# A change to a kernel

A Trainium2 kernel in raw Bass. Each change is traced through the code before it is run; then its result is given, and at the end why.

## The inputs

From the reference program:

~~~python
D_MODEL = 1024
BATCH = 1
SEQ = 256
DEPTH = 1
D_SSM = D_MODEL // 2
SSM_GROUP = 16
N_SSM_GROUPS = D_SSM // SSM_GROUP
SSM_STATE = 64
DT_MIN = 1e-3
DT_MAX = 1e-1
N_HEADS = 8
N_KV_HEADS = 2
HEAD_DIM = 64
D_ATTN = N_HEADS * HEAD_DIM
D_KV = N_KV_HEADS * HEAD_DIM
IDX_HEADS = 16
IDX_DIM = 64
TOPK = 256
Q_BLOCK = 128
ROPE_THETA = 10000.0
N_EXPERTS = 32
TOP_K_EXPERTS = 4
D_EXPERT = D_MODEL
SWIGLU_LIMIT = 7.0
SWIGLU_ALPHA = 1.702
RMS_EPS = 1e-5
NEG = -1e30
N_BRANCHES = 2
IN_SPLITS = (D_SSM, D_ATTN, D_KV, D_KV, IDX_HEADS * IDX_DIM, IDX_DIM, IDX_HEADS, D_MODEL, D_MODEL)
D_IN = sum(IN_SPLITS)
IN_OFFSETS = tuple(sum(IN_SPLITS[:i + 1]) for i in range(len(IN_SPLITS) - 1))
kernel_name = "hybrid_s5_dsa_moe_block"
~~~

The reference program's inputs, by name, type and shape:

~~~text
x: float32 [1, 256, 1024]
norm1_g: float32 [1, 1024]
w_in: float32 [1, 1024, 4432]
b_gate: float32 [1, 2, 1024]
ssm_lam_re: float32 [1, 32, 64]
ssm_lam_im: float32 [1, 32, 64]
ssm_log_dt: float32 [1, 32]
ssm_b_re: float32 [1, 32, 64, 16]
ssm_b_im: float32 [1, 32, 64, 16]
ssm_c_re: float32 [1, 32, 16, 64]
ssm_c_im: float32 [1, 32, 16, 64]
ssm_d: float32 [1, 32, 16]
w_glu: float32 [1, 512, 512]
b_glu: float32 [1, 512]
w_proj_ssm: float32 [1, 512, 1024]
w_proj_attn: float32 [1, 512, 1024]
w_out: float32 [1, 1024, 1024]
norm2_g: float32 [1, 1024]
w_router: float32 [1, 1024, 32]
b_router: float32 [1, 32]
w_moe_in: float32 [1, 32, 1024, 2048]
b_moe_in: float32 [1, 32, 2048]
w_moe_out: float32 [1, 32, 1024, 1024]
b_moe_out: float32 [1, 32, 1024]
norm_f_g: float32 [1024]
~~~

## The kernel

This version passes the check below. Parts that the changes do not touch are left out, as marked.

~~~python
import math
from contextlib import ExitStack
import numpy as np
import concourse.bass as bass
from concourse import mybir
P = 128
T = 256
TT = T // P
D = 1024
KD = D // P
DS = 512
KS = DS // P
G, PS, H = 32, 64, 16
NCH = G * PS // P
NH, NKV, HD = 8, 2, 64
IH, ID = 16, 64
NSEL = min(256, T // 4)
NE, TOPE, F = 32, 4, 1024
KF = F // P
LIMIT, ALPHA = 7.0, 1.702
EPS = 1e-5
NEG = -1e30
GONE = -3e38
FAR = 1024.0
SLOTS = 64
PASSES = T // SLOTS
NX = 7
LEAD = 4
TWO_PI = 2.0 * math.pi
C_U, C_Q, C_K, C_V, C_QI, C_KI, C_WI, C_GS, C_GA, C_END = 0, 512, 1024, 1152, 1280, 2304, 2368, 2384, 3408, 4432
TOK = [(C_QI + 221 * n, min(221, C_GS - C_QI - 221 * n)) for n in range(5)] \
    + [(C_K, 256), (C_Q, 256), (C_Q + 256, 256)]
NTOK = C_GS - C_Q
TB_ID, TB_COS, TB_SIN, TB_SLOT, TB_EXP, TB_TRI, TB_ONE, TB_CAUSAL, TB_END = \
    [int(v) for v in np.cumsum([0, P, TT * 64, TT * 32, SLOTS, NE, P, P, TT * T])]
def constant_tables():
# ... lines 37 to 42 left out
    for tt in range(TT):
# ... lines 44 to 53 left out
JOBS = (["X0", "X1", "X2", "X3", "U0", "U1", "T0", "T1", "T2", "T3", "T4", "T5", "T6", "T7"]
# ... lines 55 to 58 left out
JOB = {name: n for n, name in enumerate(JOBS)}
CHUNKS = (["U0", "U1"] + [f"T{n}" for n in range(8)] + [f"S{n}" for n in range(4)] + ["A0", "GLU", "A1", "A2", "A3"]
          + ["PS0", "PS1", "PA0", "PA1"] + [f"W{n}" for n in range(4)])
CHUNK = {name: n for n, name in enumerate(CHUNKS)}
NSLOT = 4
SLOT = {name: n % NSLOT for n, name in enumerate(CHUNKS)}
def loads_until(name):
    return CHUNK[name] // NSLOT + 1
def before(name):
    return CHUNKS[CHUNK[name] - NSLOT]
def build(nc, io, out):
    fp32, i32, u32 = mybir.dt.float32, mybir.dt.int32, mybir.dt.uint32
    ALU, ACT, AX = mybir.AluOpType, mybir.ActivationFunctionType, mybir.AxisListType
    with ExitStack() as ctx:
        def sb(name, shape, dt=fp32):
            return ctx.enter_context(nc.sbuf_tensor(name, shape, dt))
        def sem(name):
            return ctx.enter_context(nc.semaphore(name))
        SW = 2048
        NW_IN, NW_OUT = KD, KF // 2
        NW = NW_IN + NW_OUT
        ring = sb("ring", [P, NW * SW])
        def early(at, *dims):
            n = int(np.prod(dims))
            v = ring[:, at:at + n]
            if len(dims) == 2:
                v = v.rearrange("p (a b) -> p a b", a=dims[0])
            return v
# ... lines 87 to 97 left out
        table = sb("table", [P, TB_END])
        x = sb("x", [P, TT, D])
        xs = sb("xs", [P, TT, D])
        x_t = sb("x_t", [P, KD, T])
# ... lines 102 to 109 left out
        par = sb("par", [P, 24, NCH])
        stat = sb("stat", [P, 64])
        w_rout = sb("w_rout", [P, KD, NE])
        b_rout = sb("b_rout", [P, NE])
        late = sb("late", [P, 7840])
        flag = sb("flag", [1, 1], i32)
        ident = table[:, TB_ID:TB_ID + P]
        cos_t = table[:, TB_COS:TB_COS + TT * 64].rearrange("p (t d) -> p t d", t=TT)
        sin_t = table[:, TB_SIN:TB_SIN + TT * 32].rearrange("p (t d) -> p t d", t=TT)
        tables_256 = table[:, TB_ID:TB_ID + 2 * P]
        slot_no = table[:, TB_SLOT:TB_SLOT + SLOTS]
        exp_no = table[:, TB_EXP:TB_EXP + NE]
        tri = table[:, TB_TRI:TB_TRI + P]
        ones = table[:, TB_ONE:TB_ONE + P]
        causal = table[:, TB_CAUSAL:TB_CAUSAL + TT * T].rearrange("p (t s) -> p t s", t=TT)
        V_G1, V_G2, V_BG, V_BGLU, V_D, V_LR, V_LI = 0, 8, 16, 32, 36, 40, 56
        L_RE, L_IM = vec[:, V_LR:V_LR + NCH], vec[:, V_LI:V_LI + NCH]
        ptok = late[:, 0:TT * NTOK].rearrange("p (t n) -> p t n", t=TT)
        o = TT * NTOK
# ... lines 129 to 143 left out
        def cut(at, n):
            return late[:, at:at + n]
# ... lines 146 to 152 left out
        def act_tile(k):
            return act_t[:, 2 * (k // 4) + k % 2, k // 2 % 2, :]
# ... lines 155 to 164 left out
        top8f = cut(928, TT * 8).rearrange("p (t k) -> p t k", t=TT)
        topw = cut(944, TT * 8).rearrange("p (t k) -> p t k", t=TT)
        hot4 = cut(960, TT * TOPE * NE).rearrange("p (t k e) -> p t k e", t=TT, k=TOPE)
        hot4w = cut(1216, TT * TOPE * NE).rearrange("p (t k e) -> p t k e", t=TT, k=TOPE)
        final = xs
        ps = ctx.enter_context(nc.psum_tensor("ps", [P, 8, 512], fp32))
        rot = [ps[:, 0, :], ps[:, 1, :]]
        extra = [wbuf[:, SLOT[f"W{n}"], :] for n in range(4)] \
            + [mixed[:, :, :].rearrange("p k t -> p (k t)"), cut(5792, SW),
               x_t[:, :, :].rearrange("p k t -> p (k t)")]
        gfin = ring[:, 0:D]
        ident_in, tables_in, vec_in, misc_in, bnat_in, cnat_in = [sem(n) for n in (
            "ident_in", "tables_in", "vec_in", "misc_in", "bnat_in", "cnat_in")]
        x_in = [sem(f"x_in{t}") for t in range(TT)]
        spare_ok = sem("spare_ok")
        w_slot_in = [sem(f"w_slot_in{n}") for n in range(NSLOT)]
        zeroed = sem("zeroed")
        sum_sq, root, x_norm = sem("sum_sq"), sem("root"), sem("x_norm")
        rot_done, rot_free = sem("rot_done"), sem("rot_free")
# ... lines 184 to 186 left out
        bu_done, bu_used, w_rot, scanned, x_state, y_done, y_raw_ok = [sem(n) for n in (
            "bu_done", "bu_used", "w_rot", "scanned", "x_state", "y_done", "y_raw_ok")]
# ... lines 189 to 192 left out
        logit_done, logit_used, row_max, expd, prob_ok, att_done, att_out = [sem(n) for n in (
            "logit_done", "logit_used", "row_max", "expd", "prob_ok", "att_done", "att_out")]
        gated_a = sem("gated_a")
        proj_done, mixed_ok, wout_done, x1_ok = [sem(n) for n in ("proj_done", "mixed_ok", "wout_done", "x1_ok")]
        rlogit_sb = sem("rlogit_sb")
        rlogit, top_ok, top_exp, picked_ok, placed, route_ok, flag_ok, gates_tr, gates_t_ok = [sem(n) for n in (
            "rlogit", "top_ok", "top_exp", "picked_ok", "placed", "route_ok", "flag_ok", "gates_tr",
            "gates_t_ok")]
        moe_in = [sem(f"moe_in{n}") for n in range(NW)]
        extra_in = [sem(f"extra_in{n}") for n in range(NX)]
        b_in_in, b_out_in, gfin_in = sem("b_in_in"), sem("b_out_in"), sem("gfin_in")
        chunk_used = sem("chunk_used")
        hot_ok, gathered, h_tok_ok, h_trans, h_sel_ok, chosen_ok, z_gate, z_lin, sig_ok, z_prod, act_ok, act_trans, \
            act_t_ok, y_tok_ok, gated_eq, gated_ok, gated_trans, gated_t_ok, sum_ok = [sem(n) for n in (
                "hot_ok", "gathered", "h_tok_ok", "h_trans", "h_sel_ok", "chosen_ok", "z_gate", "z_lin", "sig_ok",
                "z_prod", "act_ok", "act_trans", "act_t_ok", "y_tok_ok", "gated_eq", "gated_ok", "gated_trans",
                "gated_t_ok", "sum_ok")]
        place_ok = sem("place_ok")
        first_rstd, rstd_ok = sem("first_rstd"), sem("rstd_ok")
        first_sum_ok, under_gains = sem("first_sum_ok"), [sem(f"under_gains{t}") for t in range(TT)]
        out_ready, stored = [sem(f"out_ready{t}") for t in range(TT)], sem("stored")
        v_chain, a_chain, g_chain = sem("v_chain"), sem("a_chain"), sem("g_chain")
        w_in = io["w_in"].rearrange("(k p) n -> p k n", p=P)
        w_glu = io["w_glu"].rearrange("(k p) n -> p k n", p=P)
        w_ps = io["w_proj_ssm"].rearrange("(k p) n -> p k n", p=P)
        w_pa = io["w_proj_attn"].rearrange("(k p) n -> p k n", p=P)
        w_out = io["w_out"].rearrange("(k p) n -> p k n", p=P)
        vector_rows = [(V_G1, io["norm1_g"], 8), (V_G2, io["norm2_g"], 8), (V_BG, io["b_gate"], 16),
                       (V_BGLU, io["b_glu"], 4), (V_D, io["ssm_d"], 4), (V_LR, io["ssm_lam_re"], NCH),
# ... lines 222 to 239 left out
        def chunk_arrived(eng, name):
            eng.wait_ge(w_slot_in[SLOT[name]], 16 * loads_until(name))
        def chunk_done(name):
            if name == "GLU":
                return rot_done, JOB["GLU1"] + 1
            if name[:2] == "PS":
                return rot_done, JOB[f"PS{2 * int(name[-1]) + 1}"] + 1
            if name[:2] == "PA":
                return proj_done, 2 * (int(name[-1]) + 1)
            if name[0] == "W":
                return wout_done, int(name[1]) + 1
            return rot_done, JOB[name] + 1
        def expert_chunk(e, c):
            if c < NW_IN:
                return io["w_moe_in"][bass.ds(e, 1), c * P:(c + 1) * P, :].rearrange("o p n -> p (o n)")
            r = (c - NW_IN) * 2 * P
            return io["w_moe_out"][bass.ds(e, 1), r:r + 2 * P, :].rearrange("o (k p) n -> p (o k) n", p=P)
        def ring_slot(c):
            v = ring[:, c * SW:(c + 1) * SW]
            return v if c < NW_IN else v.rearrange("p (k n) -> p k n", k=2)
        def passes(eng, one_pass):
            one_pass(0, 0)
            eng.wait_ge(flag_ok, 1)
            most = eng.value_load(flag[0:1, 0:1], min_val=0, max_val=T)
            with eng.Fori(1, PASSES) as c:
                with eng.If(most > c * SLOTS):
                    one_pass(c, c * NE)
                eng.end_ifs()
        def split(n):
            return NCH if n < 32 else 10
        block = ctx.enter_context(nc.Block())
        @block.sync
        def _(sp):
            sp.dma_start(x[:, 0, :], io["x"][0:P, :]).then_inc(x_in[0], 16)
            for at, src, n in vector_rows:
                sp.dma_start(vec_rows[at:at + n, :], src.rearrange("(r c) -> r c", c=P)).then_inc(vec_in, 16)
            sp.dma_start(dt_pair[:, :], io["ssm_log_dt"].rearrange("(j g) -> j g", g=2)).then_inc(vec_in, 16)
            def load(name):
                if CHUNK[name] >= NSLOT:
                    sp.wait_ge(*chunk_done(before(name)))
                dst, src = chunk_view(name)
                sp.dma_start(dst, src).then_inc(w_slot_in[SLOT[name]], 16)
            load("U0")
            load("U1")
            sp.wait_ge(zeroed, 4)
            for n, name in enumerate(("ssm_b_re", "ssm_b_im")):
                src = io[name].rearrange("(j two) p h -> two p j h", two=2)
                for q in range(2):
                    dst = b_nat[n][64 * q:64 * q + 64].rearrange("p a (b two h) -> p two (a b) h", two=2, h=H)
                    sp.dma_start(dst[:, q], src[q]).then_inc(bnat_in, 16)
            for n, name in enumerate(("ssm_c_re", "ssm_c_im")):
                src = io[name].rearrange("(a b) h p -> b h a p", b=8)
                for b in range(8):
                    q = b % 2
                    sp.dma_start(c_nat[n][16 * b:16 * b + 16, :, 64 * q:64 * q + 64], src[b]).then_inc(cnat_in, 16)
            sp.dma_start(w_rout[:, :, :], io["w_router"].rearrange("(k p) e -> p k e", p=P)).then_inc(misc_in, 16)
            sp.dma_start(b_rout[:, :], io["b_router"].unsqueeze(0).to_broadcast([P, NE])).then_inc(misc_in, 16)
            for name in CHUNKS[2:CHUNK["W2"]]:
                load(name)
            sp.wait_ge(rot_free, JOB["GLU1"] + 1)
            sp.wait_ge(y_ssm_ok, 1)
            for n in range(NW_IN - 1):
                sp.dma_start(ring_slot(n), expert_chunk(0, n)).then_inc(moe_in[n], 16)
            load("W2")
            load("W3")
            sp.wait_ge(mixed_ok, 4)
            for n in range(NW_IN - 1, NW):
                sp.dma_start(ring_slot(n), expert_chunk(0, n)).then_inc(moe_in[n], 16)
            for n in range(4):
                sp.dma_start(b_in[NE * n:NE * n + NE], io["b_moe_in"][:, 512 * n:512 * n + 512]).then_inc(b_in_in, 16)
            for n in range(2):
                sp.dma_start(b_out[NE * n:NE * n + NE], io["b_moe_out"][:, 512 * n:512 * n + 512]).then_inc(
                    b_out_in, 16)
            for n, done in enumerate(((wout_done, 1), (wout_done, 2), (wout_done, 3), (wout_done, 4),
                                      (wout_done, 4), (att_done, 2), (rlogit, 1))):
                sp.wait_ge(*done)
                sp.dma_start(extra[n], expert_chunk(1, n)).then_inc(extra_in[n], 16)
            def one_pass(c, first):
                def load_chunk(e, n, odd):
                    sp.wait_ge(chunk_used, (e + first - (2 if n < NX else 1)) * NW + n + 1)
                    dst, done = (extra[n], extra_in[n]) if odd and n < NX else (ring_slot(n), moe_in[n])
                    sp.dma_start(dst, expert_chunk(e, n)).then_inc(done, 16)
                if isinstance(c, int):
                    for e in range(2, LEAD + 1):
                        for n in range(NX):
                            load_chunk(e, n, e % 2)
                        for n in range(NX, NW):
                            load_chunk(e - 1, n, (e - 1) % 2)
                    for n in range(NX, NW):
                        load_chunk(LEAD, n, 0)
                    for n in range(NW):
                        load_chunk(LEAD + 1, n, 1)
                with sp.Fori(LEAD // 2 + 1 if isinstance(c, int) else 0, NE // 2) as m:
                    for odd in range(2):
                        for n in range(NW):
                            load_chunk(2 * m + odd, n, odd)
            passes(sp, one_pass)
            sp.dma_start(gfin, io["norm_f_g"].unsqueeze(0).to_broadcast([P, D])).then_inc(gfin_in, 16)
            for t in range(TT):
                sp.wait_ge(out_ready[t], 1)
                sp.dma_start(out[t * P:(t + 1) * P, :], final[:, t, :]).then_inc(stored, 16)
            sp.wait_ge(stored, 16 * TT)
        @block.gpsimd
        def _(gp):
            chain = [0]
            def link(ins):
                chain[0] += 1
                ins.then_inc(g_chain, 1)
                gp.wait_ge(g_chain, chain[0])
            gp.memset(stat[:, 60:61], 1.0).then_inc(spare_ok, 1)
            for v in b_nat + c_nat + b_t + [k_t]:
# ... lines 351 to 367 left out
            def rope(c, heads, job, parts=None):
# ... lines 369 to 374 left out
                sn = sin_t.unsqueeze(2).to_broadcast([P, TT, heads, 32])
                gp.wait_ge(rot_free, JOB[job] + 1)
                gp.tensor_tensor(a, src, cb, ALU.mult)
                gp.tensor_tensor(b[:, :, :, 0:32], src[:, :, :, 32:64], sn, ALU.mult)
# ... lines 379 to 383 left out
                ropes[0] += 1
                gp.wait_ge(roped, ropes[0])
            ropes = [0]
            def rotated(i):
                gp.wait_ge(scanned, 2 * i + 2)
                if i:
                    gp.wait_ge(y_done, i)
                gp.tensor_tensor(xs_re, prod_out[0], prod_out[1], ALU.subtract)
                gp.tensor_tensor(xs_im, prod_out[2], prod_out[3], ALU.add).then_inc(x_state, 1)
            gp.wait_ge(c_ready, 1)
            gp.wait_ge(tables_in, 16)
            rope(C_QI, IH, "T4")
            rotated(0)
            rope(C_K, NKV, "T5")
            rotated(1)
            gp.wait_ge(bu_done, 4)
            rope(C_KI, 1, "T4", [(slice(0, 1), ki_two[:, :, n:n + 1, :]) for n in range(2)])
            rotated(2)
            qv = ptok[:, :, 0:NH * HD].rearrange("p t (h g d) -> p g t h d", g=2, d=HD)
            rope(C_Q, NH, "T7", [(slice(4 * g, 4 * g + 4), qv[:, g]) for g in range(2)])
            rotated(3)
            gp.memset(ki_t, 0.0).then_inc(zeroed, 1)
            gp.wait_ge(att_done, 2)
            gp.memset(gated_t, 0.0).then_inc(zeroed, 1)
            gp.wait_ge(gfin_in, 16)
            gp.wait_ge(x1_ok, 6)
            gp.tensor_tensor(final[:, 0, :], x[:, 0, :], gfin, ALU.mult).then_inc(under_gains[0], 1)
        @block.scalar
        def _(ac):
            ac.dma_start(ident, io["tables"][:, TB_ID:TB_ID + P]).then_inc(ident_in, 16)
            ac.dma_start(x[:, 1, :], io["x"][P:2 * P, :]).then_inc(x_in[1], 16)
            ac.dma_start(table[:, TB_ID + P:], io["tables"][:, TB_ID + P:]).then_inc(tables_in, 16)
            chain = [0]
            def link(ins):
                chain[0] += 1
                ins.then_inc(a_chain, 1)
                ac.wait_ge(a_chain, chain[0])
            def squares(t):
                return ac.activation(mixed[:, 4 * t:4 * t + 4, :], x[:, t, :].rearrange("p (k s) -> p k s", k=4),
                                     ACT.Square, accum_out=stat[:, t:t + 1])
            def ready(function):
                link(ac.activation(stat[:, 61:62], stat[:, 60:61], function))
            ac.wait_ge(spare_ok, 1)
# ... lines 427 to 429 left out
            ac.wait_ge(x_in[1], 16)
            squares(1).then_inc(sum_sq, 1)
            ac.wait_ge(sum_sq, 2)
            ac.activation(stat[:, 4:6], stat[:, 2:4], ACT.Sqrt).then_inc(root, 1)
            def job(name):
                ac.wait_ge(rot_done, JOB[name] + 1)
                return rot[JOB[name] % 2]
            def norm_t(name, n, gain):
                b = job(name)
                for k in (2 * n, 2 * n + 1):
                    i = ac.activation(x_t[:, k, :], b[:, (k % 2) * T:(k % 2) * T + T], ACT.Copy,
                                      scale=vec[:, gain + k:gain + k + 1])
                i.then_inc(rot_free, 1)
# ... lines 443 to 465 left out
            def gate(letter, dst, at, n):
                b = job(f"{letter}{n}")
                for m in (2 * n, 2 * n + 1):
                    i = ac.activation(dst[:, m, :], b[:, (m % 2) * T:(m % 2) * T + T], ACT.Sigmoid,
                                      bias=vec[:, at + m:at + m + 1])
                i.then_inc(rot_free, 1)
# ... lines 472 to 498 left out
            def exponentials(t):
                w = P * (t + 1)
                ac.wait_ge(row_max, t + 1)
                for h in range(NH):
                    i = ac.activation(logit[:, h, 0:w], logit[:, h, 0:w], ACT.Exp,
                                      bias=stat[:, 8 + h:9 + h], accum_out=stat[:, 16 + h:17 + h])
                i.then_inc(expd, 1)
            def attended(t):
                for n in range(2 * (t + 1)):
                    b = job(f"P{t}_{n}")
                    ac.activation(prob_t[:, 512 * n:512 * n + 512], b, ACT.Copy).then_inc(rot_free, 1)
                ac.wait_ge(att_done, t + 1)
                ac.activation(y_att[:, :, t * P:t * P + P], ps[:, 2 + t, :].rearrange("p (k t) -> p k t", k=KS),
                              ACT.Copy).then_inc(att_out, 1)
# ... lines 513 to 531 left out
            for n in range(4):
# ... lines 533 to 540 left out
                if n:
                    norm_t(f"HX{n - 1}", n - 1, V_G2)
            ac.wait_ge(sum_sq, 4)
            ac.activation(stat[:, 4:6], stat[:, 2:4], ACT.Sqrt).then_inc(root, 1)
            norm_t("HX3", 3, V_G2)
            ac.wait_ge(rlogit, 1)
            ac.activation(rsum, ps[:, 2, 0:T], ACT.Copy).then_inc(rlogit_sb, 1)
            ready(ACT.Exp)
            ac.wait_ge(rstd_ok, 1)
            for t in range(TT):
                ac.activation(xs[:, t, :], x[:, t, :], ACT.Copy, scale=stat[:, 6 + t:7 + t]).then_inc(x_norm, 1)
            ac.wait_ge(top_ok, 1)
            ac.activation(topw[:, :, 0:TOPE], topw[:, :, 0:TOPE], ACT.Exp).then_inc(top_exp, 1)
            def one_pass(c, first):
                def gathered_rows(j):
                    ac.wait_ge(gathered, j + 1)
                    ac.activation(h_tok, ps[:, 3, :], ACT.Copy).then_inc(h_tok_ok, 1)
                def body(j, tail=False):
                    ac.wait_ge(z_gate, j + 1)
                    ac.activation(sig, gate_z, ACT.Sigmoid, scale=ALPHA).then_inc(sig_ok, 1)
                    if not tail:
                        gathered_rows(j + 1)
                    ac.wait_ge(act_trans, j + 1)
                    ac.activation(act_t, ps[:, 0, :].rearrange("p (j q s) -> p j q s", q=2, s=SLOTS),
                                  ACT.Copy).then_inc(act_t_ok, 1)
                    ac.wait_ge(chunk_used, j * NW + NW)
                    ac.activation(y_tok, ps[:, 2, :], ACT.Copy).then_inc(y_tok_ok, 1)
                gathered_rows(first)
                body(first)
                with ac.Fori(1, NE - 1) as e:
                    body(e + first)
                body(first + NE - 1, tail=True)
            passes(ac, one_pass)
            ready(ACT.Sqrt)
            for n in range(2 * TT):
                t, q = n // 2, n % 2
                ac.wait_ge(x1_ok, 4 + n + 1)
                i = ac.activation(late[:, 512 * n:512 * n + 512], x[:, t, 512 * q:512 * q + 512], ACT.Square,
                                  accum_out=stat[:, 48 + n:49 + n])
            i.then_inc(sum_sq, 1)
            ac.wait_ge(sum_sq, 6)
            ac.activation(stat[:, 4:6], stat[:, 2:4], ACT.Sqrt).then_inc(root, 1)
            ac.wait_ge(rstd_ok, 2)
            ac.wait_ge(under_gains[1], 1)
            ac.activation(final[:, 1, :], final[:, 1, :], ACT.Copy, scale=stat[:, 7:8]).then_inc(out_ready[1], 1)
        @block.vector
        def _(ve):
            chain = [0]
            def link(ins):
                chain[0] += 1
                ins.then_inc(v_chain, 1)
                ve.wait_ge(v_chain, chain[0])
            def tt(out_, a, b, op):
                return ve.tensor_tensor(out_, a, b, op)
            def rstd(n, done):
                ve.wait_ge(sum_sq, 2 * n + 1)
                ve.tensor_scalar(stat[:, 2:4], stat[:, 0:2], 1.0 / D, EPS, ALU.mult, ALU.add).then_inc(sum_sq, 1)
                ve.wait_ge(root, n + 1)
                ve.reciprocal(stat[:, 6:8], stat[:, 4:6]).then_inc(done, 1)
                ve.wait_ge(done, max(n, 1))
            rstd(0, first_rstd)
            for t in range(TT):
                ve.tensor_scalar(xs[:, t, :], x[:, t, :], stat[:, 6 + t:7 + t], None, ALU.mult).then_inc(x_norm, 1)
            ve.wait_ge(vec_in, 16 * 8)
            ve.tensor_copy(dt_rows[:, :].rearrange("j (g p) -> j g p", g=2),
# ... lines 606 to 613 left out
            DT, LRDT, MAG, ANG, RED, SIN_, HALF, COS = 0, 1, 2, 3, 4, 5, 6, 7
# ... lines 615 to 745 left out
            def choose_keys(t):
                w = P * (t + 1)
                link(tt(score[:, t, 0:w], score[:, t, 0:w], causal[:, t, 0:w], ALU.add))
                src = score[:, t, 0:w]
                dst = taken[:, t, 0:w]
                for n in range(NSEL // 8):
                    link(ve.max(stat[:, 24:32], src))
                    link(ve.match_replace(dst, stat[:, 24:32], src, GONE))
                    src = dst
                link(ve.tensor_scalar(dst, dst, GONE, -NEG, ALU.is_equal, ALU.mult))
                link(ve.tensor_scalar(dst, dst, NEG, None, ALU.add))
                link(tt(bias[:, t, 0:w], dst, causal[:, t, 0:w], ALU.min))
            def mask(t):
                w = P * (t + 1)
                ve.wait_ge(logit_done, t + 1)
                lg = ps[:, 4:8, :].rearrange("p b (h s) -> p (b h) s", s=T)[:, :, 0:w]
                if t:
                    ve.wait_ge(rot_done, JOB["P0_1"] + 1)
                link(ve.scalar_tensor_tensor(logit[:, :, 0:w], lg, HD ** -0.5,
                                             bias[:, t, 0:w].unsqueeze(1).to_broadcast([P, NH, w]),
                                             ALU.mult, ALU.add))
                ve.tensor_reduce(stat[:, 8:16], logit[:, :, 0:w], AX.X, ALU.max, negate=True).then_inc(row_max, 1)
            def probabilities(t):
                w = P * (t + 1)
                ve.wait_ge(expd, t + 1)
                link(ve.reciprocal(stat[:, 32:40], stat[:, 16:24]))
                tt(logit[:, :, 0:w], logit[:, :, 0:w],
                   stat[:, 32:40].unsqueeze(2).to_broadcast([P, NH, w]), ALU.mult).then_inc(prob_ok, 1)
# ... lines 774 to 837 left out
            def gates_out():
                ve.wait_ge(gates_tr, 1)
                link(ve.tensor_reduce(stat[0:1, 44:45], ps[0:1, 2, T:T + NE], AX.X, ALU.max))
                ve.tensor_copy(flag[:, :], stat[0:1, 44:45]).then_inc(flag_ok, 1)
                ve.tensor_copy(gates_t, ps[0:2 * NE, 2, 0:T]).then_inc(gates_t_ok, 1)
            def one_pass(c, first):
# ... lines 844 to 848 left out
                def column(v, e):
                    return v[:, :, bass.ds(e, 1)].to_broadcast([P, TT, SLOTS])
                slots = slot_no.unsqueeze(1).to_broadcast([P, TT, SLOTS])
                def choose(e):
                    tt(one_hot, slots, column(place, e), ALU.is_equal).then_inc(hot_ok, 1)
                def pick_bias(e):
                    ve.tensor_copy(chosen, ident.rearrange("p (n e) -> p n e", n=4)[:, :, bass.ds(e, 1)].to_broadcast(
                        [P, 4, SLOTS])).then_inc(chosen_ok, 1)
                def take(j):
                    ve.wait_ge(h_trans, j + 1)
                    tt(h_sel, ps[:, 3, :].rearrange("p (j q s) -> p j q s", q=2, s=SLOTS),
                       vec[:, V_G2:V_G2 + KD].rearrange("p (q j) -> p j q", q=2).unsqueeze(3).to_broadcast(
                           [P, 4, 2, SLOTS]), ALU.mult).then_inc(h_sel_ok, 1)
                def weigh(j, e):
                    for q in range(2):
                        ins = tt(gated[:, :, q], slots, column(place, e), ALU.is_equal)
                    ins.then_inc(gated_eq, 1)
                    ve.wait_ge(gated_eq, j + 1)
                    for q in range(2):
                        ins = tt(gated[:, :, q], gated[:, :, q], column(gates, e), ALU.mult)
                    ins.then_inc(gated_ok, 1)
                def body(j, e, tail=False):
                    if not tail:
                        choose(e + 1)
                    ve.wait_ge(chunk_used, j * NW + NW_IN)
                    z = ps[:, 0:2, :].rearrange("p b (c g) -> p g (b c)", g=2)
                    ve.tensor_scalar(gate_z, z[:, 0], LIMIT, None, ALU.min).then_inc(z_gate, 1)
                    ve.tensor_scalar(lin_z, z[:, 1], LIMIT, -LIMIT, ALU.min, ALU.max).then_inc(z_lin, 1)
                    ve.wait_ge(z_lin, j + 1)
                    ve.scalar_tensor_tensor(act, lin_z, 1.0, gate_z, ALU.add, ALU.mult).then_inc(z_prod, 1)
                    ve.wait_ge(z_prod, j + 1)
                    ve.wait_ge(sig_ok, j + 1)
                    tt(act, act, sig, ALU.mult).then_inc(act_ok, 1)
                    weigh(j, e)
                    if not tail:
                        pick_bias(e + 1)
                        take(j + 1)
                    ve.wait_ge(gated_trans, j + 1)
                    for q in range(2):
                        r = slice(64 * q, 64 * q + SLOTS)
                        ins = ve.tensor_copy(gated_t[r, q, :], ps[r, 1, 0:T])
                    ins.then_inc(gated_t_ok, 1)
# ... lines 891 to 897 left out
                if isinstance(c, int):
                    gates_out()
                body(first, 0)
                with ve.Fori(1, NE - 1) as e:
                    body(e + first, e)
                body(first + NE - 1, NE - 1, tail=True)
                ve.wait_ge(first_sum_ok, c + 1)
                ve.tensor_copy(stat[:, 62:63], stat[:, 60:61])
            passes(ve, one_pass)
            for n in range(2 * TT):
                t, q = n // 2, n % 2
                if n == 2:
                    ve.wait_ge(sum_ok, 1)
                part = x[:, t, 512 * q:512 * q + 512]
                tt(part, part, ps[:, 4 + n, :], ALU.add).then_inc(x1_ok, 1)
            ve.wait_ge(gfin_in, 16)
            ve.wait_ge(x1_ok, 8)
            tt(final[:, 1, :], x[:, 1, :], gfin, ALU.mult).then_inc(under_gains[1], 1)
            ve.wait_ge(sum_sq, 5)
            link(ve.tensor_reduce(stat[:, 0:2], stat[:, 48:52].rearrange("p (t n) -> p t n", t=TT), AX.X, ALU.add))
            rstd(2, rstd_ok)
            ve.wait_ge(under_gains[0], 1)
            ve.tensor_scalar(final[:, 0, :], final[:, 0, :], stat[:, 6:7], None, ALU.mult).then_inc(out_ready[0], 1)
        @block.tensor
        def _(pe):
            def job(name):
                n = JOB[name]
                if n >= 2:
                    pe.wait_ge(rot_free, n - 1)
                return rot[n % 2]
            def keep_busy(n, bank):
                for _ in range(n):
                    pe.matmul(ps[:, bank, 0:T], idle_w, idle_x, start=True, stop=True)
# ... lines 931 to 936 left out
            pe.transpose(ps[:, 7, 0:72], vec_rows[:, :], ident[0:72, 0:72])
            pe.transpose(ps[:, 7, 128:128 + NCH], dt_rows[:, :], ident[0:NCH, 0:NCH]).then_inc(small_t, 1)
            def norm_t(name, n, src):
                b = job(name)
                for k in (2 * n, 2 * n + 1):
                    for t in range(TT):
                        i = pe.transpose(b[:, (k % 2) * T + t * P:(k % 2) * T + t * P + P],
                                         src[:, t, k * P:k * P + P], ident)
                i.then_inc(rot_done, 1)
            keep_busy(1, 3)
            pe.wait_ge(x_norm, TT)
            for n in range(4):
                norm_t(f"X{n}", n, xs)
            def feature_job(name, src, kt, first_m, slot):
                b = job(name)
                for m in range(2):
                    for k in range(kt):
                        i = pe.matmul(b[:, m * T:m * T + T], slot[:, k, (first_m + m) * P:(first_m + m + 1) * P],
                                      src[:, k, :], start=(k == 0), stop=(k == kt - 1))
                i.then_inc(rot_done, 1)
# ... lines 957 to 973 left out
            def bu(i):
                if i == 0:
                    pe.wait_ge(b_ready, 1)
                    pe.wait_ge(c_ready, 1)
                    pe.wait_ge(rot_free, JOB["U1"] + 1)
                else:
                    pe.wait_ge(bu_used, i)
                for n in range(2):
                    for a in range(4):
                        ins = pe.matmul(ps[:, 4 + 2 * n + a // 2, (a % 2) * T:(a % 2) * T + T],
                                        b_t[n][:, 4 * i + a, :], u_in[:, i, :], start=True, stop=True)
                ins.then_inc(bu_done, 1)
            def y_out(i):
                pe.wait_ge(x_state, i + 1)
                for n, v in enumerate((xs_re, xs_im)):
                    for a in range(4):
                        ins = pe.matmul(ps[32 * a:32 * a + 32, 2 + i // 2, (i % 2) * T:(i % 2) * T + T],
                                        c_t[n][:, i, 32 * a:32 * a + 32], v[:, a, :], start=(n == 0), stop=(n == 1))
                ins.then_inc(y_done, 1)
            def token_job(n):
                w = TOK[n][1]
                chunk_arrived(pe, f"T{n}")
                slot = chunk_view(f"T{n}")[0]
                b = job(f"T{n}")
                for t in range(TT):
                    for k in range(KD):
                        i = pe.matmul(b[:, t * w:t * w + w], x_t[:, k, t * P:t * P + P], slot[:, k, :],
                                      start=(k == 0), stop=(k == KD - 1))
                i.then_inc(rot_done, 1)
            def gate_job(letter, n):
                chunk_arrived(pe, f"{letter}{n}")
                feature_job(f"{letter}{n}", x_t, KD, 0, chunk_view(f"{letter}{n}")[0])
# ... lines 1006 to 1023 left out
            def trans_job(name, cols_of):
                b = job(name)
                for n, c in enumerate(cols_of):
                    for t in range(TT):
                        i = pe.transpose(b[:, n * T + t * P:n * T + t * P + P], c(t), ident)
                i.then_inc(rot_done, 1)
# ... lines 1030 to 1053 left out
            def logits(t):
                w = P * (t + 1)
                if t:
                    pe.wait_ge(row_max, t)
                for h in range(NH // 2):
                    i = pe.matmul(ps[:, 4 + h, :].rearrange("p (n s) -> p n s", n=2)[:, :, 0:w],
                                  q_t[:, h, t * P:t * P + P], k_t[:, :, 0:w], start=True, stop=True)
                i.then_inc(logit_done, 1)
# ... lines 1062 to 1110 left out
            for n in range(4):
                chunk_arrived(pe, f"W{n}")
                slot = chunk_view(f"W{n}")[0]
                for t in range(TT):
                    for k in range(KD):
                        i = pe.matmul(ps[:, 4 + n, t * T:t * T + 256], mixed[:, k, t * P:t * P + P], slot[:, k, :],
                                      start=(k == 0), stop=(k == KD - 1))
                i.then_inc(wout_done, 1)
                if n:
                    pe.wait_ge(x1_ok, n)
                    norm_t(f"HX{n - 1}", n - 1, x)
            pe.wait_ge(x1_ok, 4)
            norm_t("HX3", 3, x)
            for k in range(KD):
# ... lines 1125 to 1128 left out
                if k == 6:
                    pe.wait_ge(rot_free, JOB["HX3"] + 1)
                i = pe.matmul(ps[32 * c:32 * c + 32, 2, 0:T], w_rout[:, k, :], x_t[:, k, :],
                              start=(k < 4), stop=(k >= 4))
            i.then_inc(rlogit, 1)
            pe.wait_ge(rlogit_sb, 1)
            for t in range(TT):
                i = pe.transpose(ps[:, 3, t * P:t * P + P], rsum[:, t * P:t * P + P], ident)
            i.then_inc(rlogit, 1)
            idle_w, idle_x = ident, tables_256
            keep_busy(6, 7)
            pe.wait_ge(picked_ok, 1)
            pe.matmul(ps[:, 3, 0:TT * NE], tri, picked[:, :, :].rearrange("p t e -> p (t e)"), start=True, stop=False)
            pe.matmul(ps[:, 3, NE:2 * NE], ones, picked[:, 0, :], start=False, stop=True).then_inc(placed, 1)
            def gates_turned():
                pe.wait_ge(route_ok, 1)
                for t in range(TT):
                    pe.transpose(ps[0:2 * NE, 2, t * P:t * P + P], gates_two[:, t].rearrange("p q e -> p (q e)"), ident)
                pe.matmul(ps[:, 2, T:T + NE], ones, picked[:, 0, :], start=True, stop=False)
                pe.matmul(ps[:, 2, T:T + NE], ones, picked[:, 1, :], start=False, stop=True).then_inc(gates_tr, 1)
            def one_pass(c, first):
                def gather(j):
                    pe.wait_ge(hot_ok, j + 1)
                    for t in range(TT):
                        for q in range(2):
                            i = pe.matmul(ps[64 * q:64 * q + SLOTS, 3, :], one_hot[:, t, :],
                                          xs[:, t, 512 * q:512 * q + 512], start=(t == 0), stop=(t == TT - 1))
                    i.then_inc(gathered, 1)
                def gather_t(j):
                    pe.wait_ge(h_tok_ok, j + 1)
                    for n in range(4):
                        i = pe.transpose(ps[:, 3, n * P:n * P + P], h_tok[:, n * P:n * P + P], ident)
                    i.then_inc(h_trans, 1)
                def scatter(j, done=None, start=False):
                    pe.wait_ge(y_tok_ok, j + 1)
                    for t in range(TT):
                        for q in range(2):
                            i = pe.matmul(ps[:, 4 + 2 * t + q, :], gated_t[:, q, t * P:t * P + P], y_tok,
                                          start=start, stop=False, skip_group_check=True)
                        if done is not None and t == 0:
                            i.then_inc(done, 1)
                def body(j, pair, odd, head=False, tail=False):
                    pe.wait_ge(h_sel_ok, j + 1)
                    if not head:
                        pe.wait_ge(gated_t_ok, j)
                    for k in range(KD):
                        if k >= NX:
                            pe.wait_ge(moe_in[k], 16 * j + 16)
                        elif odd:
                            pe.wait_ge(extra_in[k], 16 * pair + 16)
                        else:
                            pe.wait_ge(moe_in[k], 16 * pair + 16)
                        w = extra[k] if odd and k < NX else ring[:, k * SW:(k + 1) * SW]
                        for n in range(4):
                            r = slice(64 * (n % 2), 64 * (n % 2) + SLOTS)
                            i = pe.matmul(ps[r, n // 2, :], h_sel[:, k % 4, k // 4, :], w[:, 512 * n:512 * n + 512],
                                          start=(k == 0), stop=(k == KD - 1))
                        i.then_inc(chunk_used, 1)
                        if k == 0:
                            if head and isinstance(c, int):
                                pe.wait_ge(b_in_in, 16 * 4)
                            pe.wait_ge(chosen_ok, j + 1)
                            for n in range(4):
                                r = slice(64 * (n % 2), 64 * (n % 2) + SLOTS)
                                pe.matmul(ps[r, n // 2, :], chosen[:, n, :], b_in, start=False, stop=False)
                        if tail and isinstance(c, int) and k < 2 * TT:
                            if k == 0:
                                pe.wait_ge(gates_t_ok, 1)
                                pe.wait_ge(b_out_in, 16 * 2)
                            t, q = k // 2, k % 2
                            r = slice(NE * q, NE * q + NE)
                            pe.matmul(ps[:, 4 + k, :], gates_t[r, t * P:t * P + P], b_out[r, :], start=False,
                                      stop=False, skip_group_check=True)
                    if not head:
                        scatter(j - 1, start=isinstance(c, int) and isinstance(j, int) and j == 1)
                    if not tail:
                        gather(j + 1)
                    pe.wait_ge(act_ok, j + 1)
                    for n in range(4):
                        i = pe.transpose(ps[:, 0, n * P:n * P + P], act[:, n * P:n * P + P], ident)
                    i.then_inc(act_trans, 1)
                    pe.wait_ge(gated_ok, j + 1)
                    for t in range(TT):
                        i = pe.transpose(ps[:, 1, t * P:t * P + P], gated[:, t].rearrange("p q s -> p (q s)"), ident)
                    i.then_inc(gated_trans, 1)
                    if not tail:
                        gather_t(j + 1)
                    pe.wait_ge(act_t_ok, j + 1)
                    for k in range(KF):
                        c_ = NW_IN + k // 2
                        if k % 2 == 0:
                            pe.wait_ge(moe_in[c_], 16 * j + 16)
                        w = ring[:, c_ * SW + (k % 2) * D:c_ * SW + (k % 2) * D + D]
                        for q in range(2):
                            i = pe.matmul(ps[64 * q:64 * q + SLOTS, 2, :], act_tile(k), w[:, 512 * q:512 * q + 512],
                                          start=(k == 0), stop=(k == KF - 1))
                        if k % 2:
                            i.then_inc(chunk_used, 1)
                if isinstance(c, int):
                    pe.wait_ge(x_norm, 2 * TT)
                gather(first)
                gather_t(first)
# ... lines 1231 to 1245 left out
_INS = ["x", "norm1_g", "w_in", "b_gate", "ssm_lam_re", "ssm_lam_im", "ssm_log_dt", "ssm_b_re", "ssm_b_im",
        "ssm_c_re", "ssm_c_im", "ssm_d", "w_glu", "b_glu", "w_proj_ssm", "w_proj_attn", "w_out", "norm2_g",
        "w_router", "b_router", "w_moe_in", "b_moe_in", "w_moe_out", "b_moe_out", "norm_f_g"]
_FLAT = {"norm1_g", "b_gate", "ssm_lam_re", "ssm_lam_im", "ssm_log_dt", "ssm_d", "b_glu", "norm2_g", "b_router",
         "norm_f_g"}
def kernel(**inputs):
# ... lines 1252 to 1255 left out
    for name in _INS + ["tables"]:
# ... lines 1257 to 1265 left out
        io[name] = nc.dram_tensor(f"in_{name}", a.shape, mybir.dt.from_np(a.dtype), kind="ExternalInput").ap()
    out = nc.dram_tensor("out_0", (T, D), mybir.dt.float32, kind="ExternalOutput").ap()
# ... lines 1268 to 1271 left out
~~~

## The check

Each version is built for the chip and then run in the instruction-level simulator with its race detector on. The run must end, and the outputs must be finite and agree with the reference within bounds. A version can fail by a data race, a semaphore race, a deadlock, NaN or inf, wrong values, a read of memory that it has not written, or a refusal by the build. The simulator fills memory that was never written with NaN and refuses most reads of bytes that still belong to an earlier tile.

## Change 1, to the kernel above

~~~diff
--- before.py
+++ after.py
@@ -24,7 +24,7 @@
 FAR = 1024.0
 SLOTS = 64
 PASSES = T // SLOTS
-NX = 7
+NX = 8
 LEAD = 4
 TWO_PI = 2.0 * math.pi
 C_U, C_Q, C_K, C_V, C_QI, C_KI, C_WI, C_GS, C_GA, C_END = 0, 512, 1024, 1152, 1280, 2304, 2368, 2384, 3408, 4432
@@ -116,7 +116,6 @@
         ident = table[:, TB_ID:TB_ID + P]
         cos_t = table[:, TB_COS:TB_COS + TT * 64].rearrange("p (t d) -> p t d", t=TT)
         sin_t = table[:, TB_SIN:TB_SIN + TT * 32].rearrange("p (t d) -> p t d", t=TT)
-        tables_256 = table[:, TB_ID:TB_ID + 2 * P]
         slot_no = table[:, TB_SLOT:TB_SLOT + SLOTS]
         exp_no = table[:, TB_EXP:TB_EXP + NE]
         tri = table[:, TB_TRI:TB_TRI + P]
@@ -171,7 +170,7 @@
         rot = [ps[:, 0, :], ps[:, 1, :]]
         extra = [wbuf[:, SLOT[f"W{n}"], :] for n in range(4)] \
             + [mixed[:, :, :].rearrange("p k t -> p (k t)"), cut(5792, SW),
-               x_t[:, :, :].rearrange("p k t -> p (k t)")]
+               x_t[:, :, :].rearrange("p k t -> p (k t)"), x[:, :, :].rearrange("p t d -> p (t d)")]
         gfin = ring[:, 0:D]
         ident_in, tables_in, vec_in, misc_in, bnat_in, cnat_in = [sem(n) for n in (
             "ident_in", "tables_in", "vec_in", "misc_in", "bnat_in", "cnat_in")]
@@ -209,7 +208,7 @@
                 "gated_t_ok", "sum_ok")]
         place_ok = sem("place_ok")
         first_rstd, rstd_ok = sem("first_rstd"), sem("rstd_ok")
-        first_sum_ok, under_gains = sem("first_sum_ok"), [sem(f"under_gains{t}") for t in range(TT)]
+        sum_open, tile_ok, first_sum_ok, under_gains = sem("sum_open"), sem("tile_ok"), sem("first_sum_ok"), [sem(f"under_gains{t}") for t in range(TT)]
         out_ready, stored = [sem(f"out_ready{t}") for t in range(TT)], sem("stored")
         v_chain, a_chain, g_chain = sem("v_chain"), sem("a_chain"), sem("g_chain")
         w_in = io["w_in"].rearrange("(k p) n -> p k n", p=P)
@@ -294,25 +293,32 @@
                     sp.dma_start(c_nat[n][16 * b:16 * b + 16, :, 64 * q:64 * q + 64], src[b]).then_inc(cnat_in, 16)
             sp.dma_start(w_rout[:, :, :], io["w_router"].rearrange("(k p) e -> p k e", p=P)).then_inc(misc_in, 16)
             sp.dma_start(b_rout[:, :], io["b_router"].unsqueeze(0).to_broadcast([P, NE])).then_inc(misc_in, 16)
-            for name in CHUNKS[2:CHUNK["W2"]]:
+            def load_first(slots):
+                for n in slots:
+                    sp.dma_start(ring_slot(n), expert_chunk(0, n)).then_inc(moe_in[n], 16)
+            for name in CHUNKS[2:CHUNK["A3"]]:
+                load(name)
+            sp.wait_ge(scanned, 8)
+            load_first((0, 1, 2, 3, 6))
+            for name in CHUNKS[CHUNK["A3"]:CHUNK["W2"]]:
                 load(name)
             sp.wait_ge(rot_free, JOB["GLU1"] + 1)
             sp.wait_ge(y_ssm_ok, 1)
-            for n in range(NW_IN - 1):
-                sp.dma_start(ring_slot(n), expert_chunk(0, n)).then_inc(moe_in[n], 16)
+            load_first((4, 5))
             load("W2")
             load("W3")
             sp.wait_ge(mixed_ok, 4)
-            for n in range(NW_IN - 1, NW):
-                sp.dma_start(ring_slot(n), expert_chunk(0, n)).then_inc(moe_in[n], 16)
+            load_first(range(7, NW))
             for n in range(4):
                 sp.dma_start(b_in[NE * n:NE * n + NE], io["b_moe_in"][:, 512 * n:512 * n + 512]).then_inc(b_in_in, 16)
             for n in range(2):
                 sp.dma_start(b_out[NE * n:NE * n + NE], io["b_moe_out"][:, 512 * n:512 * n + 512]).then_inc(
                     b_out_in, 16)
             for n, done in enumerate(((wout_done, 1), (wout_done, 2), (wout_done, 3), (wout_done, 4),
-                                      (wout_done, 4), (att_done, 2), (rlogit, 1))):
+                                      (wout_done, 4), (att_done, 2), (rlogit, 1), (x_norm, 2 * TT))):
                 sp.wait_ge(*done)
+                if n == NX - 1:
+                    sp.wait_ge(sum_open, 1)
                 sp.dma_start(extra[n], expert_chunk(1, n)).then_inc(extra_in[n], 16)
             def one_pass(c, first):
                 def load_chunk(e, n, odd):
@@ -405,9 +411,6 @@
             gp.memset(ki_t, 0.0).then_inc(zeroed, 1)
             gp.wait_ge(att_done, 2)
             gp.memset(gated_t, 0.0).then_inc(zeroed, 1)
-            gp.wait_ge(gfin_in, 16)
-            gp.wait_ge(x1_ok, 6)
-            gp.tensor_tensor(final[:, 0, :], x[:, 0, :], gfin, ALU.mult).then_inc(under_gains[0], 1)
         @block.scalar
         def _(ac):
             ac.dma_start(ident, io["tables"][:, TB_ID:TB_ID + P]).then_inc(ident_in, 16)
@@ -571,11 +574,12 @@
                     body(e + first)
                 body(first + NE - 1, tail=True)
             passes(ac, one_pass)
-            ready(ACT.Sqrt)
             for n in range(2 * TT):
-                t, q = n // 2, n % 2
-                ac.wait_ge(x1_ok, 4 + n + 1)
-                i = ac.activation(late[:, 512 * n:512 * n + 512], x[:, t, 512 * q:512 * q + 512], ACT.Square,
+                if n == 2:
+                    ac.wait_ge(sum_ok, 1)
+                elif n == 0:
+                    ac.wait_ge(tile_ok, 1)
+                i = ac.activation(late[:, 512 * n:512 * n + 512], ps[:, 4 + n, :], ACT.Square,
                                   accum_out=stat[:, 48 + n:49 + n])
             i.then_inc(sum_sq, 1)
             ac.wait_ge(sum_sq, 6)
@@ -904,15 +908,13 @@
                 ve.wait_ge(first_sum_ok, c + 1)
                 ve.tensor_copy(stat[:, 62:63], stat[:, 60:61])
             passes(ve, one_pass)
-            for n in range(2 * TT):
-                t, q = n // 2, n % 2
-                if n == 2:
+            ve.tensor_copy(stat[:, 63:64], stat[:, 60:61]).then_inc(tile_ok, 1)
+            ve.wait_ge(gfin_in, 16)
+            for t in range(TT):
+                if t:
                     ve.wait_ge(sum_ok, 1)
-                part = x[:, t, 512 * q:512 * q + 512]
-                tt(part, part, ps[:, 4 + n, :], ALU.add).then_inc(x1_ok, 1)
-            ve.wait_ge(gfin_in, 16)
-            ve.wait_ge(x1_ok, 8)
-            tt(final[:, 1, :], x[:, 1, :], gfin, ALU.mult).then_inc(under_gains[1], 1)
+                ins = tt(final[:, t, :], ps[:, 4 + 2 * t:6 + 2 * t, :].rearrange("p b n -> p (b n)"), gfin, ALU.mult)
+                ins.then_inc(under_gains[t], 1)
             ve.wait_ge(sum_sq, 5)
             link(ve.tensor_reduce(stat[:, 0:2], stat[:, 48:52].rearrange("p (t n) -> p t n", t=TT), AX.X, ALU.add))
             rstd(2, rstd_ok)
@@ -1135,8 +1137,10 @@
             for t in range(TT):
                 i = pe.transpose(ps[:, 3, t * P:t * P + P], rsum[:, t * P:t * P + P], ident)
             i.then_inc(rlogit, 1)
-            idle_w, idle_x = ident, tables_256
-            keep_busy(6, 7)
+            for n in range(2 * TT):
+                i = pe.matmul(ps[:, 4 + n, :], ident, x[:, n // 2, 512 * (n % 2):512 * (n % 2) + 512], start=True,
+                              stop=False, skip_group_check=True)
+            i.then_inc(sum_open, 1)
             pe.wait_ge(picked_ok, 1)
             pe.matmul(ps[:, 3, 0:TT * NE], tri, picked[:, :, :].rearrange("p t e -> p (t e)"), start=True, stop=False)
             pe.matmul(ps[:, 3, NE:2 * NE], ones, picked[:, 0, :], start=False, stop=True).then_inc(placed, 1)
@@ -1159,12 +1163,12 @@
                     for n in range(4):
                         i = pe.transpose(ps[:, 3, n * P:n * P + P], h_tok[:, n * P:n * P + P], ident)
                     i.then_inc(h_trans, 1)
-                def scatter(j, done=None, start=False):
+                def scatter(j, done=None):
                     pe.wait_ge(y_tok_ok, j + 1)
                     for t in range(TT):
                         for q in range(2):
                             i = pe.matmul(ps[:, 4 + 2 * t + q, :], gated_t[:, q, t * P:t * P + P], y_tok,
-                                          start=start, stop=False, skip_group_check=True)
+                                          start=False, stop=False, skip_group_check=True)
                         if done is not None and t == 0:
                             i.then_inc(done, 1)
                 def body(j, pair, odd, head=False, tail=False):
@@ -1200,7 +1204,7 @@
                             pe.matmul(ps[:, 4 + k, :], gates_t[r, t * P:t * P + P], b_out[r, :], start=False,
                                       stop=False, skip_group_check=True)
                     if not head:
-                        scatter(j - 1, start=isinstance(c, int) and isinstance(j, int) and j == 1)
+                        scatter(j - 1)
                     if not tail:
                         gather(j + 1)
                     pe.wait_ge(act_ok, j + 1)
~~~

### Trace

1. Hunks in order.
 - `NX = 8`; `tables_256` is dropped; `extra[7]` is `x` flattened.
 - New semaphores `sum_open` and `tile_ok`.
 - sync: expert 0 chunks 0, 1, 2, 3, 6 load after `scanned` 8 and before `A3`; 4, 5 at the old point; 7..11 after `mixed_ok` 4. `extra[7]` loads after `x_norm` 4 and `sum_open` 1.
 - gpsimd: the final product goes.
 - scalar: squares read PSUM banks 4..7, gated by `tile_ok` and `sum_ok`; `ready(ACT.Sqrt)` goes.
 - vector: `tile_ok` copy into `stat[:, 63:64]`; residual adds go; `final` is PSUM times `gfin`.
 - tensor: `keep_busy(6, 7)` is replaced by four identity matmuls of `x` into banks 4..7; scatter always has `start=False`.

2. Ring counts with `NW=12`, `NW_IN=8`. Do the waits match the loads for slot 7? Before the pass, `moe_in[0..11]` each reach 16 and `extra_in[0..7]` each reach 16. Experts 2, 3, 4 load n=0..7; the same trips load n=8..11 of experts 1, 2, 3; then n=8..11 of 4, then all of 5, then `Fori(3, 16)` gives experts 6..31. For k=7 the tensor engine now takes `elif odd: extra_in[k], 16 * pair + 16` or `moe_in[k], 16 * pair + 16`. Expert 0: moe 16. Expert 1: extra 16. Expert 16: pair 8, moe 144, after nine even loads. Expert 31: pair 15, extra 256, after sixteen odd loads. Second-matrix chunks remain at `16 * j + 16`. They agree.

3. Reuse: expert 2, n=7 waits `chunk_used >= 8`, reached by expert 0's k=7. Expert 3, n=7 waits (3-2)*12+8 = 20, reached by expert 1's k=7, the last reader of `extra[7]`. Expert 1, n=8 waits 9, expert 0's first output chunk. None waits on a load that sync issues later. A second pass begins with e=0, first=32, n=7 at 30*12+8, expert 30's use of ring slot 7. Closed.

4. Is `x` dead when `extra[7]` lands on it? Readers are the `HX` transposes and the four identity matmuls on the tensor queue, the scalar squares before `sum_sq` 4 (partly left out), and the scalar copies that bring `x_norm` from 2 to 4. Matmuls complete in program order by the Trainium skill's TensorE page, so `sum_open` on the last covers the tensor readers. Sync waits for both. The vector residual writes are covered by `x1_ok` 4, met before the matmuls. Later readers of `x` were the gpsimd product, vector adds, vector's own product and scalar squares; all four are rewritten or removed. Closed. `x` is [128, 2, 1024], 2048 elements, exactly `SW`.

5. Can the added loads deadlock? `x_norm` 4 follows `rstd_ok` on vector; `sum_open` follows `rlogit` and `rlogit_sb`. Neither needs `extra[7]`. `for n == NX - 1` is 7, the new entry. Closed.

6. PSUM seed. `pe.wait_ge(x1_ok, 4)` precedes `HX3`, so vector has finished reading banks 4..7 and `x` is final. Bank 4+n receives `x[:, n // 2, 512 * (n % 2)...]`, matching scatter's `4 + 2 * t + q`. Each matmul covers 128 partitions and 512 columns with `start=True`, setting the bits over a whole bank. The Trainium skill's PSUM page says a matmul without the first flag adds where the bit is set. Printed later writers of banks 4..7 are scatter and the `b_out` matmuls, both `start=False`; `placed` uses bank 3, gates bank 2, the experts banks 0..3. Dropping scatter's `start` at j=1 is therefore required and present. Sum = x + experts + bias, as before.

7. Operands. Identity matmul: fp32 in SBUF, 512 columns, one bank. Vector product: one PSUM input spanning two banks, 1024 contiguous elements, and `gfin` [P, 1024] in SBUF; one PSUM tensor input is within the rule. ACTIVATE reads one bank. `stat[:, 63:64]` has no other printed user.

8. Early ring loads. Which `early` buffers lie in slots 0..3 and 6? Those declarations and the rope scratch are left out. `scanned` 8 says vector finished the four scans; it does not itself say that gpsimd finished `rope(C_Q...)` or `rotated(3)`. If their scratch were in those slots there would be a race; slots 4 and 5 keep the later waits, consistent with the surviving buffers being there. This remains unproved. For deadlock: `GLU` comes before `A1` in `CHUNKS`, and its input needs the scans' outputs; `A3` is not an input to the scans. The exact job order is partly left out, but printed lines show no cycle.

9. `keep_busy` after the change: `idle_w, idle_x` keep their earlier definitions, left out. The only printed late call is removed. The removed call's other waits: none.

10. End of a pass. Vector waits `first_sum_ok >= c + 1`, then copies. With later passes skipped, the value from pass 0 stands. The new copy carries `tile_ok`, so scalar's reads of banks 4 and 5 follow the first half of the last scatter. Banks 6 and 7 wait `sum_ok` on scalar and on vector. While tensor writes 6 and 7 both readers are in 4 and 5. No read against write.

11. Two readers: could vector's product over banks 4, 5 overlap scalar's squares of bank 4 or 5? Nothing orders them: scalar waits `tile_ok`, vector only `gfin_in`. The Trainium skill's PSUM page counts ACT read against DVE read of one bank and quadrant as `PSUM_COLLISION` on hardware. This is a real hazard on silicon. For the check, both are reads with no conflicting bytes, so the values do not change; whether its detector counts read against read is not shown. It stays open.

12. Scratch: squares write `late[:, 0:2048]`. The n=0,1 writes formerly followed `x1_ok` 5, itself issued by vector after `first_sum_ok`; `tile_ok` stands at the same place. n=2,3 follow `sum_ok`. Vector's earlier reads of `late` complete before the `tile_ok` copy. No new overlap.

13. `final` is `xs`. The last gather reading it precedes the last body's arithmetic, through `h_trans`, before vector's product. `gfin` lands on ring slot 0 after sync's last wait, (31-1)*12+12 = 372, past expert 30, the last even expert; expert 31 uses `extra[0]`. `gfin_in` is waited before both products.

14. Tail counts: squares bring `sum_sq` to 5, `rstd(2)` to 6, `root` to 3, `rstd_ok` to 2. `under_gains[0]` and `[1]` are raised once each by vector; the scaling of each half waits on its own. `x1_ok` ends at 4 and no printed wait asks for more. `ready(ACT.Sqrt)` only warmed the table and advanced a self-consistent chain.

15. Weighing. Counts, seeds and tail orders close. Open are the unseen early buffers and the read-read bank overlap. The riskiest new access is the DMA of expert 1's chunk 7 over `x`, closed by `sp.wait_ge(sum_open, 1)` together with `x_norm` 4. The forecast is a pass, with a bank conflict or ring race as the main alternative.

Verdict before the run: it passes the check (chance of passing: 69 in 100).

### Result

The version failed with a data race.

~~~text
PsumBankConflict: PSUM bank conflict (core 0): Activation READ(ps) and the earlier DVE READ(ps) both use PSUM bank 4, partitions 0-31, and nothing orders them: the earlier instruction is DVE instruction #725 and engine Activation is only synchronized with DVE instructions through #724.
Prior Instruction I-2014 : DVE TensorTensor wait:S[gfin_in]>=16 out=[dt.float32@xs_set:[[2048, 128], [1, 1024]]] in=[dt.float32@ps_set+2048:[[4096, 128], [1, 1024]], dt.float32@ring_set:[[24576, 128], [1, 1024]]] op=AluOpType.mult  update:S[under_gains0]++1
Current Instruction I-1214 : ACT Activation wait:S[tile_ok]>=1 out=[dt.float32@late_set:[[7840, 128], [1, 512]], dt.float32@stat_set+48:[[64, 128], [1, 1]]] in=[dt.float32@ps_set+2048:[[4096, 128], [1, 512]], 0, 1, 0] func=ActivationFunctionType.Square 
~~~

## Trying a fix

Step 11 found it. Its unordered pair is DVE #725, the product waiting on `gfin_in`, and ACT I-1214, the first square waiting on `tile_ok`, which follows only #724. Scalar must wait for each half's product; banks 6 and 7 need the same.

~~~diff
--- before.py
+++ after.py
@@ -580,4 +580,6 @@
                 elif n == 0:
                     ac.wait_ge(tile_ok, 1)
+                if n % 2 == 0:
+                    ac.wait_ge(under_gains[n // 2], 1)
                 i = ac.activation(late[:, 512 * n:512 * n + 512], ps[:, 4 + n, :], ACT.Square,
                                   accum_out=stat[:, 48 + n:49 + n])
~~~

`under_gains[0]` puts the squares of banks 4 and 5 after their product, and `under_gains[1]` does so for 6 and 7. Both products precede vector's wait for `sum_sq` 5, so no cycle forms. The scalar reads of 4 and 5 may overlap only the work on 6 and 7. The early ring loads ran before this message without one of their own, which favours a pass; wrong values at the end remain possible. Chance of passing: 90 in 100.

The patched version passed the check.

The run confirms that one wait per half, on `under_gains[0]` and `under_gains[1]`, cures the fault, and the check ends without another one; the patched version was not run on a chip. It gives up the overlap of each half's squares with that half's product, so the squares of banks 4 and 5 now also wait behind `gfin_in`. Scalar's own waits on `tile_ok` and `sum_ok` become redundant.

## Why change 1 failed

The deciding rule comes from the Trainium skill's PSUM page: two engines may not access one bank and quadrant at once, reads against reads included. It measured a ScalarE read with a VectorE read raising `PSUM_COLLISION`, mostly with wrong data, so the values computed on a chip could be wrong if the two overlap in time. Before the change only vector read these banks here; scalar squared `x` in SBUF.

The trace in hindsight. Step 11 found the exact pair and the missing wait, and cited the right page, but left the case open: "whether its detector counts read against read is not shown". The page makes two reads a conflict, so the pair could have been taken as the failure. Step 15 then forecast a pass with this fault still unclosed. Its "tail orders close" does not hold for the pair of step 11, which sits in that tail and which step 15 itself lists as open.

Step 10 noted that both readers are in banks 4 and 5 and closed on "No read against write", too narrow a test for PSUM. It also passed over the two reads of banks 6 and 7, released to both engines by the same `sum_ok`.

Step 7 judged the two-bank product legal for its one engine without asking which other engine reads those banks.

Step 8's doubt about the early ring loads was not reported, and the patched version leaves those loads as they are. Its passing run shows no such race in the check; the declarations that would settle the question from the code are left out.

To carry over. When a change moves a reader from SBUF to PSUM, list every engine that touches each bank and 32-partition quadrant in that stretch and require an ordering between each pair of different engines that share one, two reads included. A shared start signal such as `sum_ok` releases both readers and orders neither against the other.
